# Handshake between TensorE and ScalarE for the turned MLA latents and rotary keys in PSUM banks 0 and 1

A Trainium2 kernel in raw Bass, reviewed for correctness before it was run.

## The reference

~~~python
import jax, jax.numpy as jnp
from jax import lax
import numpy as np
D_MODEL = 1024
BATCH = 1
SEQ = 256
DEPTH = 2
ROPE_THETA = 10000.0
LN_EPS = 1e-5
RMS_EPS = 1e-6
DEEPNORM_ALPHA = (2 * DEPTH) ** 0.25
DEEPNORM_BETA = (8 * DEPTH) ** -0.25
NEG_BIG = -1e30
FORCE_SCORE = 1e4
HEAD_DIM = 64
SWA_Q_HEADS = 8
SWA_KV_HEADS = 2
SWA_WINDOW = 128
NSA_Q_HEADS = 8
NSA_KV_HEADS = 2
NSA_CMP_LEN = 32
NSA_CMP_STRIDE = 16
NSA_CMP_HIDDEN = 128
NSA_SEL_LEN = 64
NSA_N_SEL = 16
NSA_WINDOW = 512
NSA_QUERY_BLOCK = 64
BAND_QUERY_BLOCK = 128
MIX0_WIDTH = (SWA_Q_HEADS + NSA_Q_HEADS) * HEAD_DIM
MIX0_SPLITS = (
    SWA_Q_HEADS * HEAD_DIM,
    SWA_KV_HEADS * HEAD_DIM,
    SWA_KV_HEADS * HEAD_DIM,
    NSA_Q_HEADS * HEAD_DIM,
    NSA_KV_HEADS * HEAD_DIM,
    NSA_KV_HEADS * HEAD_DIM,
    NSA_KV_HEADS * HEAD_DIM,
    NSA_KV_HEADS * HEAD_DIM,
    NSA_KV_HEADS * HEAD_DIM,
    NSA_KV_HEADS * HEAD_DIM,
    3 * NSA_Q_HEADS,
)
MIX0_IN = sum(MIX0_SPLITS)
MLA_HEADS = 16
MLA_NOPE = 64
MLA_ROPE = 32
MLA_V = 64
MLA_Q_LORA = 384
MLA_KV_LORA = 256
MLA_QUERY_BLOCK = 128
MLA_IN = MLA_Q_LORA + MLA_KV_LORA + MLA_ROPE
N_EXPERTS = 64
MOE_GROUPS = 8
MOE_TOPK_GROUPS = 4
MOE_TOP_K = 6
D_EXPERT = 256
D_SHARED = 256
MOE_ROUTED_SCALE = 2.5
MOE_ROW_BLOCK = 256
N_EVEN = (DEPTH + 1) // 2
N_ODD = DEPTH // 2
kernel_name = "hybrid_swa_nsa_mla_moe_deepnorm"
def _rope(x, pos):
    d = x.shape[-1]
    half = d // 2
    inv_freq = ROPE_THETA ** (-2.0 * jnp.arange(half, dtype=jnp.float32) / d)
    ang = pos.astype(jnp.float32)[:, None] * inv_freq[None, :]
    cos = jnp.cos(ang)[:, None, :].astype(x.dtype)
    sin = jnp.sin(ang)[:, None, :].astype(x.dtype)
    x1, x2 = x[..., :half], x[..., half:]
    return jnp.concatenate([x1 * cos - x2 * sin, x1 * sin + x2 * cos], axis=-1)
def _layer_norm(x, g, b):
    xf = x.astype(jnp.float32)
    mu = xf.mean(-1, keepdims=True)
    xc = xf - mu
    var = (xc * xc).mean(-1, keepdims=True)
    return (xc * lax.rsqrt(var + LN_EPS) * g.astype(jnp.float32) + b.astype(jnp.float32)).astype(x.dtype)
def _rms_norm(x, g):
    xf = x.astype(jnp.float32)
    y = xf * lax.rsqrt((xf * xf).mean(-1, keepdims=True) + RMS_EPS)
    return (y * g.astype(jnp.float32)).astype(x.dtype)
def _banded_attention(q, k, v, window, sinks):
    B, S, G, R, d = q.shape
    C = BAND_QUERY_BLOCK
    n_blk = S // C
    L = window + C
    scale = d ** -0.5
    kp = jnp.pad(k, ((0, 0), (window, 0), (0, 0), (0, 0)))
    vp = jnp.pad(v, ((0, 0), (window, 0), (0, 0), (0, 0)))
    q_blocks = q.reshape(B, n_blk, C, G, R, d).swapaxes(0, 1)
    def step(args):
        i, qb = args
        start = i * C
        kb = lax.dynamic_slice_in_dim(kp, start, L, axis=1)
        vb = lax.dynamic_slice_in_dim(vp, start, L, axis=1)
        s = jnp.einsum('bqgrd,bkgd->bgrqk', qb, kb).astype(jnp.float32) * scale
        tq = start + jnp.arange(C)
        tk = start - window + jnp.arange(L)
        diff = tq[:, None] - tk[None, :]
        mask = (diff >= 0) & (diff < window) & (tk[None, :] >= 0)
        s = jnp.where(mask, s, -jnp.inf)
        if sinks is not None:
            sink = jnp.broadcast_to(sinks.astype(jnp.float32).reshape(1, G, R, 1, 1), s.shape[:-1] + (1,))
            p = jax.nn.softmax(jnp.concatenate([sink, s], axis=-1), axis=-1)[..., 1:]
        else:
            p = jax.nn.softmax(s, axis=-1)
        return jnp.einsum('bgrqk,bkgd->bqgrd', p.astype(vb.dtype), vb)
    o = lax.map(step, (jnp.arange(n_blk), q_blocks))
    return o.swapaxes(0, 1).reshape(B, S, G, R, d)
def _causal_attention(q, k, v):
    B, S, H, dq = q.shape
    dv = v.shape[-1]
    C = MLA_QUERY_BLOCK
    n_blk = S // C
    scale = dq ** -0.5
    q_blocks = q.reshape(B, n_blk, C, H, dq).swapaxes(0, 1)
    tk = jnp.arange(S)
    def step(args):
        i, qb = args
        tq = i * C + jnp.arange(C)
        s = jnp.einsum('bqhd,bkhd->bhqk', qb, k).astype(jnp.float32) * scale
        s = jnp.where(tk[None, :] <= tq[:, None], s, -jnp.inf)
        p = jax.nn.softmax(s, axis=-1)
        return jnp.einsum('bhqk,bkhd->bqhd', p.astype(v.dtype), v)
    o = lax.map(step, (jnp.arange(n_blk), q_blocks))
    return o.swapaxes(0, 1).reshape(B, S, H, dv)
def _compress(t, pe, w1, w2):
    B, S, G, d = t.shape
    n_cmp = (S - NSA_CMP_LEN) // NSA_CMP_STRIDE + 1
    idx = np.arange(n_cmp)[:, None] * NSA_CMP_STRIDE + np.arange(NSA_CMP_LEN)[None, :]
    blk = t[:, idx] + pe[:, None, :]
    blk = blk.transpose(0, 1, 3, 2, 4).reshape(B, n_cmp, G, NSA_CMP_LEN * d)
    return jax.nn.gelu(blk @ w1) @ w2
def _nsa_cmp_sel(q, kc, vc, ks, vs):
    B, S, G, R, d = q.shape
    n_cmp = kc.shape[1]
    n_sb = S // NSA_SEL_LEN
    n_sel = min(NSA_N_SEL, n_sb)
    C = NSA_QUERY_BLOCK
    n_qb = S // C
    scale = d ** -0.5
    cs = np.arange(n_cmp) * NSA_CMP_STRIDE
    bs = np.arange(n_sb) * NSA_SEL_LEN
    ov = np.clip(np.minimum(cs[:, None] + NSA_CMP_LEN, bs[None, :] + NSA_SEL_LEN)
                 - np.maximum(cs[:, None], bs[None, :]), 0, None) / NSA_CMP_LEN
    overlap = jnp.asarray(ov, dtype=jnp.float32)
    cmp_end = jnp.asarray(cs + NSA_CMP_LEN - 1)
    ks_blk = ks.reshape(B, n_sb, NSA_SEL_LEN, G, d).transpose(0, 3, 1, 2, 4)
    vs_blk = vs.reshape(B, n_sb, NSA_SEL_LEN, G, d).transpose(0, 3, 1, 2, 4)
    bi = jnp.arange(B)[:, None, None, None]
    gi = jnp.arange(G)[None, :, None, None]
    blk_ids = jnp.arange(n_sb)
    q_blocks = q.reshape(B, n_qb, C, G, R, d).swapaxes(0, 1)
    def step(args):
        i, qb = args
        tq = i * C + jnp.arange(C)
        s_c = jnp.einsum('bqgrd,bngd->bgrqn', qb, kc).astype(jnp.float32) * scale
        mask_c = cmp_end[None, :] <= tq[:, None]
        s_c = jnp.where(mask_c, s_c, NEG_BIG)
        p_c = jnp.exp(s_c - s_c.max(-1, keepdims=True)) * mask_c
        p_c = p_c / jnp.maximum(p_c.sum(-1, keepdims=True), 1e-30)
        o_c = jnp.einsum('bgrqn,bngd->bqgrd', p_c.astype(vc.dtype), vc)
        imp = jnp.einsum('bgrqn,nm->bgqm', p_c, overlap)
        cur = tq // NSA_SEL_LEN
        forced = ((blk_ids[None, :] == 0) | (blk_ids[None, :] == cur[:, None])
                  | (blk_ids[None, :] == cur[:, None] - 1))
        future = blk_ids[None, :] * NSA_SEL_LEN > tq[:, None]
        score = jnp.where(forced, FORCE_SCORE, jnp.where(future, -1.0, imp))
        _, idx = lax.top_k(score, n_sel)
        kg = ks_blk[bi, gi, idx]
        vg = vs_blk[bi, gi, idx]
        tk = idx[..., None] * NSA_SEL_LEN + jnp.arange(NSA_SEL_LEN)
        mask_s = (tk <= tq[None, None, :, None, None])[:, :, None]
        s_s = jnp.einsum('bqgrd,bgqnld->bgrqnl', qb, kg).astype(jnp.float32) * scale
        s_s = jnp.where(mask_s, s_s, -jnp.inf)
        p_s = jax.nn.softmax(s_s.reshape(B, G, R, C, n_sel * NSA_SEL_LEN), axis=-1).reshape(s_s.shape)
        o_s = jnp.einsum('bgrqnl,bgqnld->bqgrd', p_s.astype(vg.dtype), vg)
        return o_c, o_s
    o_c, o_s = lax.map(step, (jnp.arange(n_qb), q_blocks))
    o_c = o_c.swapaxes(0, 1).reshape(B, S, G, R, d)
    o_s = o_s.swapaxes(0, 1).reshape(B, S, G, R, d)
    return o_c, o_s
def _swa_nsa_mixer(x, w_in, sinks, pe_k, w_ck1, w_ck2, pe_v, w_cv1, w_cv2, w_out):
    B, S, _ = x.shape
    pos = jnp.arange(S)
    parts = jnp.split(x @ w_in, [int(c) for c in np.cumsum(MIX0_SPLITS)[:-1]], axis=-1)
    qa, ka, va, qb, kc, vc, ksl, vsl, kw, vw, gates = parts
    heads = lambda t, h: t.reshape(B, S, h, HEAD_DIM)
    ra = SWA_Q_HEADS // SWA_KV_HEADS
    rb = NSA_Q_HEADS // NSA_KV_HEADS
    qa = _rope(heads(qa, SWA_Q_HEADS), pos).reshape(B, S, SWA_KV_HEADS, ra, HEAD_DIM)
    ka = _rope(heads(ka, SWA_KV_HEADS), pos)
    o_swa = _banded_attention(qa, ka, heads(va, SWA_KV_HEADS), SWA_WINDOW, sinks)
    qb = _rope(heads(qb, NSA_Q_HEADS), pos).reshape(B, S, NSA_KV_HEADS, rb, HEAD_DIM)
    k_cmp = _compress(heads(kc, NSA_KV_HEADS), pe_k, w_ck1, w_ck2)
    n_cmp = k_cmp.shape[1]
    k_cmp = _rope(k_cmp, jnp.arange(n_cmp) * NSA_CMP_STRIDE + NSA_CMP_LEN - 1)
    v_cmp = _compress(heads(vc, NSA_KV_HEADS), pe_v, w_cv1, w_cv2)
    k_sel = _rope(heads(ksl, NSA_KV_HEADS), pos)
    o_cmp, o_sel = _nsa_cmp_sel(qb, k_cmp, v_cmp, k_sel, heads(vsl, NSA_KV_HEADS))
    o_win = _banded_attention(qb, _rope(heads(kw, NSA_KV_HEADS), pos), heads(vw, NSA_KV_HEADS),
                              NSA_WINDOW, None)
    g = jax.nn.sigmoid(gates.astype(jnp.float32)).astype(x.dtype).reshape(B, S, 3, NSA_KV_HEADS, rb, 1)
    o_nsa = g[:, :, 0] * o_cmp + g[:, :, 1] * o_sel + g[:, :, 2] * o_win
    o = jnp.concatenate([o_swa.reshape(B, S, -1), o_nsa.reshape(B, S, -1)], axis=-1)
    return o @ w_out
def _mla_mixer(x, w_in, q_norm, kv_norm, w_uq, w_ukv, w_out):
    B, S, _ = x.shape
    pos = jnp.arange(S)
    c_q, c_kv, k_r = jnp.split(x @ w_in, [MLA_Q_LORA, MLA_Q_LORA + MLA_KV_LORA], axis=-1)
    q = (_rms_norm(c_q, q_norm) @ w_uq).reshape(B, S, MLA_HEADS, MLA_NOPE + MLA_ROPE)
    kv = (_rms_norm(c_kv, kv_norm) @ w_ukv).reshape(B, S, MLA_HEADS, MLA_NOPE + MLA_V)
    q = jnp.concatenate([q[..., :MLA_NOPE], _rope(q[..., MLA_NOPE:], pos)], axis=-1)
    k_rope = _rope(k_r.reshape(B, S, 1, MLA_ROPE), pos)
    k = jnp.concatenate([kv[..., :MLA_NOPE], jnp.broadcast_to(k_rope, (B, S, MLA_HEADS, MLA_ROPE))], axis=-1)
    o = _causal_attention(q, k, kv[..., MLA_NOPE:])
    return o.reshape(B, S, MLA_HEADS * MLA_V) @ w_out
def _moe(x, router_w, router_bias, w_gate, w_up, w_down, sh_gate, sh_up, sh_down):
    B, S, D = x.shape
    n_tok = B * S
    xf = x.reshape(n_tok, D)
    s = jax.nn.sigmoid((xf @ router_w).astype(jnp.float32))
    sb = s + router_bias.astype(jnp.float32)
    grp = sb.reshape(n_tok, MOE_GROUPS, N_EXPERTS // MOE_GROUPS)
    grp_score = lax.top_k(grp, 2)[0].sum(-1)
    _, gidx = lax.top_k(grp_score, MOE_TOPK_GROUPS)
    gmask = jnp.any(gidx[:, :, None] == jnp.arange(MOE_GROUPS)[None, None, :], axis=1)
    emask = jnp.repeat(gmask, N_EXPERTS // MOE_GROUPS, axis=1)
    _, eidx = lax.top_k(jnp.where(emask, sb, -jnp.inf), MOE_TOP_K)
    gate = jnp.take_along_axis(s, eidx, axis=1)
    gate = gate / gate.sum(-1, keepdims=True) * MOE_ROUTED_SCALE
    n_rows = n_tok * MOE_TOP_K
    flat_e = eidx.reshape(-1)
    flat_t = jnp.repeat(jnp.arange(n_tok), MOE_TOP_K)
    order = jnp.argsort(flat_e)
    e_s = flat_e[order]
    counts = jnp.bincount(flat_e, length=N_EXPERTS)
    padded = (counts + MOE_ROW_BLOCK - 1) // MOE_ROW_BLOCK * MOE_ROW_BLOCK
    starts = jnp.cumsum(counts) - counts
    pad_ends = jnp.cumsum(padded)
    pad_starts = pad_ends - padded
    dest = pad_starts[e_s] + jnp.arange(n_rows) - starts[e_s]
    n_blk = -(-(n_rows + N_EXPERTS * (MOE_ROW_BLOCK - 1)) // MOE_ROW_BLOCK)
    n_pad_rows = n_blk * MOE_ROW_BLOCK
    row_tok = jnp.zeros((n_pad_rows,), jnp.int32).at[dest].set(flat_t[order])
    row_w = jnp.zeros((n_pad_rows,), x.dtype).at[dest].set(gate.reshape(-1)[order].astype(x.dtype))
    blk_exp = jnp.minimum(jnp.searchsorted(pad_ends, jnp.arange(n_blk) * MOE_ROW_BLOCK, side='right'),
                          N_EXPERTS - 1)
    def body(acc, blk):
        tok, w, e = blk
        xb = xf[tok]
        h = jax.nn.silu(xb @ w_gate[e]) * (xb @ w_up[e])
        return acc.at[tok].add((h @ w_down[e]) * w[:, None]), None
    routed, _ = lax.scan(body, jnp.zeros_like(xf),
                         (row_tok.reshape(n_blk, MOE_ROW_BLOCK), row_w.reshape(n_blk, MOE_ROW_BLOCK), blk_exp))
    shared = (jax.nn.silu(xf @ sh_gate) * (xf @ sh_up)) @ sh_down
    return (routed + shared).reshape(B, S, D)
def setup_inputs(seed: int = 0) -> dict:
    key = jax.random.key(seed)
    keys = iter(jax.random.split(key, 40))
    def nrm(shape, scale):
        return jax.random.normal(next(keys), shape, jnp.float32) * scale
    d = D_MODEL
    return {
        'x': nrm((BATCH, SEQ, d), 1.0),
        'swa_nsa_w_in': nrm((N_EVEN, d, MIX0_IN), d ** -0.5),
        'swa_sinks': nrm((N_EVEN, SWA_Q_HEADS), 1.0),
        'nsa_cmp_pe_k': nrm((N_EVEN, NSA_CMP_LEN, HEAD_DIM), 0.5),
        'nsa_cmp_k_w1': nrm((N_EVEN, NSA_CMP_LEN * HEAD_DIM, NSA_CMP_HIDDEN), (NSA_CMP_LEN * HEAD_DIM) ** -0.5),
        'nsa_cmp_k_w2': nrm((N_EVEN, NSA_CMP_HIDDEN, HEAD_DIM), NSA_CMP_HIDDEN ** -0.5),
        'nsa_cmp_pe_v': nrm((N_EVEN, NSA_CMP_LEN, HEAD_DIM), 0.5),
        'nsa_cmp_v_w1': nrm((N_EVEN, NSA_CMP_LEN * HEAD_DIM, NSA_CMP_HIDDEN), (NSA_CMP_LEN * HEAD_DIM) ** -0.5),
        'nsa_cmp_v_w2': nrm((N_EVEN, NSA_CMP_HIDDEN, HEAD_DIM), NSA_CMP_HIDDEN ** -0.5),
        'swa_nsa_w_out': nrm((N_EVEN, MIX0_WIDTH, d), MIX0_WIDTH ** -0.5 * DEEPNORM_BETA),
        'mla_w_in': nrm((N_ODD, d, MLA_IN), d ** -0.5),
        'mla_q_norm': 1.0 + nrm((N_ODD, MLA_Q_LORA), 0.01),
        'mla_kv_norm': 1.0 + nrm((N_ODD, MLA_KV_LORA), 0.01),
        'mla_w_uq': nrm((N_ODD, MLA_Q_LORA, MLA_HEADS * (MLA_NOPE + MLA_ROPE)), MLA_Q_LORA ** -0.5),
        'mla_w_ukv': nrm((N_ODD, MLA_KV_LORA, MLA_HEADS * (MLA_NOPE + MLA_V)), MLA_KV_LORA ** -0.5),
        'mla_w_out': nrm((N_ODD, MLA_HEADS * MLA_V, d), (MLA_HEADS * MLA_V) ** -0.5 * DEEPNORM_BETA),
        'ln_mix_g': 1.0 + nrm((DEPTH, d), 0.01),
        'ln_mix_b': nrm((DEPTH, d), 0.01),
        'ln_ffn_g': 1.0 + nrm((DEPTH, d), 0.01),
        'ln_ffn_b': nrm((DEPTH, d), 0.01),
        'router_w': nrm((DEPTH, d, N_EXPERTS), d ** -0.5),
        'router_bias': nrm((DEPTH, N_EXPERTS), 0.01),
        'expert_w_gate': nrm((DEPTH, N_EXPERTS, d, D_EXPERT), d ** -0.5),
        'expert_w_up': nrm((DEPTH, N_EXPERTS, d, D_EXPERT), d ** -0.5),
        'expert_w_down': nrm((DEPTH, N_EXPERTS, D_EXPERT, d), D_EXPERT ** -0.5 * DEEPNORM_BETA),
        'shared_w_gate': nrm((DEPTH, d, D_SHARED), d ** -0.5),
        'shared_w_up': nrm((DEPTH, d, D_SHARED), d ** -0.5),
        'shared_w_down': nrm((DEPTH, D_SHARED, d), D_SHARED ** -0.5 * DEEPNORM_BETA),
    }
def reference(x, swa_nsa_w_in, swa_sinks, nsa_cmp_pe_k, nsa_cmp_k_w1, nsa_cmp_k_w2, nsa_cmp_pe_v,
              nsa_cmp_v_w1, nsa_cmp_v_w2, swa_nsa_w_out, mla_w_in, mla_q_norm, mla_kv_norm, mla_w_uq,
              mla_w_ukv, mla_w_out, ln_mix_g, ln_mix_b, ln_ffn_g, ln_ffn_b, router_w, router_bias,
              expert_w_gate, expert_w_up, expert_w_down, shared_w_gate, shared_w_up, shared_w_down):
    for layer in range(DEPTH):
        j = layer // 2
        if layer % 2 == 0:
            h = _swa_nsa_mixer(x, swa_nsa_w_in[j], swa_sinks[j], nsa_cmp_pe_k[j], nsa_cmp_k_w1[j],
                               nsa_cmp_k_w2[j], nsa_cmp_pe_v[j], nsa_cmp_v_w1[j], nsa_cmp_v_w2[j],
                               swa_nsa_w_out[j])
        else:
            h = _mla_mixer(x, mla_w_in[j], mla_q_norm[j], mla_kv_norm[j], mla_w_uq[j], mla_w_ukv[j],
                           mla_w_out[j])
        x = _layer_norm(DEEPNORM_ALPHA * x + h, ln_mix_g[layer], ln_mix_b[layer])
        f = _moe(x, router_w[layer], router_bias[layer], expert_w_gate[layer], expert_w_up[layer],
                 expert_w_down[layer], shared_w_gate[layer], shared_w_up[layer], shared_w_down[layer])
        x = _layer_norm(DEEPNORM_ALPHA * x + f, ln_ffn_g[layer], ln_ffn_b[layer])
    return x
_drawn_inputs = setup_inputs
def setup_inputs(seed=0):
    import zlib
    import numpy as np
    out = dict(_drawn_inputs(seed))
    spreads = {}
    factors = {'swa_sinks': 2.91, 'mla_q_norm': 7.863, 'mla_kv_norm': 8.0}
    for name, (base, spread) in spreads.items():
        noise = np.random.default_rng([zlib.crc32(name.encode()), seed]).standard_normal(out[name].shape)
        drawn = base * np.exp(spread * noise) if base else spread * noise
        out[name] = __import__('jax').numpy.asarray(drawn.astype(out[name].dtype))
    for name, factor in factors.items():
        out[name] = (out[name] * factor).astype(out[name].dtype)
    return out
~~~

## The kernel before

This version failed with a data race:

~~~text
PsumBankConflict: PSUM bank conflict (core 0): Activation READ(psum0) and the earlier PE WRITE(psum0) both use PSUM bank 1, partitions 0-31, and nothing orders them: the earlier instruction is PE instruction #2142 and engine Activation is only synchronized with PE instructions through #2141. Two engines may not access one 2048-byte PSUM bank within the same 32-partition quadrant at the same time, reads included and whether or not their bytes overlap (here partitions 0-31 on PE and 0-127 on Activation): the bank is one single-ported RAM per partition and the hardware does not arbitrate. On trn2 the NEFF runs to completion and NRT reports TRAINIUM_NC_ERROR_TYPE_PSUM_COLLISION (NRT_EXEC_COMPLETED_WITH_ERR, code 1004), a colliding read can return corrupted data and a colliding Activation or DVE write is mostly dropped; measured for every pairing of a PE write, an Activation read or write and a DVE read or write in one block, clean across quadrants and across banks. Order the two with a semaphore wait, or put them on different banks. (neuron-cc's scheduler fences such pairs, in a pass concourse does not run; Tile serializes the accesses to each PSUM bank.)
[cut]
~~~

Parts that the change does not touch are left out, as marked.

~~~python
from contextlib import ExitStack
import numpy as np
import concourse.bass as bass
from concourse import mybir
F32 = mybir.dt.float32
F32R = mybir.dt.float32r
U32 = mybir.dt.uint32
ALU = mybir.AluOpType
ACT = mybir.ActivationFunctionType
AX_X = mybir.AxisListType.X
P = 128
S, D = 256, 1024
TC = S // P
KC = D // P
HD, HALF = 64, 32
G, R = 2, 4
MIX0 = (512, 128, 128, 512, 128, 128, 128, 128, 128, 128, 24)
COL = [int(c) for c in np.cumsum((0,) + MIX0)]
(C_QA, C_KA, C_VA, C_QB, C_KC, C_VC, C_KS, C_VS, C_KW, C_VW, C_GT) = COL[:11]
IN0 = COL[11]
NGATE = MIX0[10]
CMP_LEN, CMP_STRIDE, CMP_HID = 32, 16, 128
NCMP = (S - CMP_LEN) // CMP_STRIDE + 1
WINDOW = 128
MH, NOPE, ROPE, MV = 16, 64, 32, 64
DQK = NOPE + ROPE
QL, KVL = 384, 256
IN1 = QL + KVL + ROPE
NE, NG, EPG, TOPG, TOPK, DE = 64, 8, 8, 4, 6, 256
ROUTED_SCALE = 2.5
LN_EPS, RMS_EPS = 1e-5, 1e-6
ALPHA = (2 * 2) ** 0.25
THETA = 10000.0
NEG = -1e30
LOWEST, PICKED = -3e38, 3e38
GELU_C = 2.0 * float(np.sqrt(2.0 / np.pi))
NSLOT = 4
NPAIR = NSLOT // 2
GE = 8
GP = GE // 2
SLOT = 3 * D * DE // P
K_ID, K_CAUSAL, K_SWA, K_COS, K_SIN = 0, 128, 384, 640, 768
K_COS1, K_SIN1, K_CCOS, K_CSIN, K_CADD, K_CMUL = 896, 960, 1024, 1088, 1152, 1182
K_SUM, K_GSUM = 1212, 1276
NCONST = 1300
CAP = 64
WIN = CAP // TC
M_BEFORE, M_ONES, M_IOTA, M_TOK, M_PASS = 0, 128, 256, 576, 578
NMOEC = 581
GROUPS = NE // GE
SHARED_DOWN = 2
KEPT_ROUND = SHARED_DOWN * 2 + 1
KEPT = KEPT_ROUND * 4 + 3
# ... lines 54 to 61 left out
def constants():
# ... lines 63 to 66 left out
    c[:, K_SUM:K_SUM + 64] = np.tile(np.eye(64), (2, 1))
    c[:, K_GSUM:K_GSUM + NGATE] = np.tile(np.eye(32)[:, 32 - NGATE:], (4, 1))
# ... lines 69 to 71 left out
    def table(pos, d):
        inv = np.float32(THETA) ** (np.float32(-2.0) * np.arange(d // 2, dtype=np.float32) / np.float32(d))
        ang = pos.astype(np.float32)[:, None] * inv.astype(np.float32)[None, :]
        return np.tile(np.cos(ang), 2), np.tile(np.sin(ang), 2)
# ... lines 76 to 90 left out
BOTH = dict(
# ... lines 92 to 95 left out
EACH = ["pick_dve", "slots_pe", "gates_dve", "gather_pe", "xhi_act", "xlo_dve", "xg_act", "xg_dve",
        "gu_pe", "silu_act", "h_dve", "spread_dve", "ht_pe", "ht_act", "down_pe", "ya_act", "yd_dve", "half_pe", "comb_pe"] + [f"{part}{k}_in" for part in ("gu", "dn") for k in range(NPAIR)]
SEMS = (
# ... lines 99 to 101 left out
    + ["proj_pe0", "proj_act0", "proj_dve0", "rope_dve0", "hsum_act", "proj_pe1", "proj_act1",
# ... lines 103 to 105 left out
       "sink_dve", "win1_in", "wuq_in", "wukv_in",
       "var_dve", "root_pool", "power_pool", "rms_dve", "cnt_pe", "cnt_act", "fill_pe", "fill_act",
       "krope_dve", "krt_pe", "krt_act", "qrope_dve", "kfull_dve", "dve_chain", "out_done"]
)
def bass_hybrid_block(nc, x, w_in0, sinks, pe_k, ck1, ck2, pe_v, cv1, cv2, w_out0, w_in1, q_norm,
# ... lines 111 to 113 left out
    with ctx:
        def sb(name, cols):
            return ctx.enter_context(nc.sbuf_tensor(name, [P, cols], F32))
        sem = {n: ctx.enter_context(nc.semaphore(n)) for n in SEMS}
# ... lines 118 to 132 left out
        PS = [ctx.enter_context(nc.psum_tensor(f"psum{i}", [P, 1024], F32)) for i in range(4)]
        BANK = [PS[i // 2][:, 512 * (i % 2):512 * (i % 2) + 512] for i in range(8)]
# ... lines 135 to 163 left out
        NB = 11
# ... lines 165 to 199 left out
        RMS_PARTS = ((0, QL), (QL, QL + KVL))
# ... lines 201 to 242 left out
        more_groups = ctx.enter_context(nc.sbuf_tensor("more_groups", [P, 1], U32))
        ACC = (PS[2], PS[3])
# ... lines 245 to 262 left out
        FILLS = 30
        FILL_BANK = (BANK[2], BANK[3], BANK[5])
        UNITS = [[unit0(n) for n in range(12)], [unit1(n) for n in range(8)]]
        EARLY = 4
# ... lines 267 to 351 left out
        WIN_PARTS = (1, 2, 2, 3)
# ... lines 353 to 435 left out
                    for j in range(2):
                        o = g * 256 + j * P
                        pe.matmul(BANK[6 + tc][:, o:o + P], vbd[g][:, 2 * j:2 * j + 2, :].rearrange("p j d -> p (j d)"),
                                  cpt[:, tc * 2 + g, :], start=tc == 1 and g == 0 and j == 0, stop=False)
        def pe_compressed_values(pe):
            pe.wait_ge(sem["gelu_dve"], 1)
            pe.wait_ge(sem["gates_act"], 2)
            for g in range(G):
                mm = pe.matmul(BANK[2][0:NCMP, 128 + g * HD:128 + (g + 1) * HD], hidw[5][:, g * NCMP:(g + 1) * NCMP],
                               cw2[0], start=True, stop=True)
            mm.then_inc(sem["kv2_pe"], 1)
            for g in range(G):
                mm = pe.matmul(BANK[3][0:NCMP, 384 + g * HD:384 + (g + 1) * HD], hidw[5][:, 32 + g * NCMP:32 + (g + 1) * NCMP],
                               cw2[1], start=True, stop=True)
            mm.then_inc(sem["gates_pe"], 1)
        HEADS = ((0, 1), (2, 3), (4,), (5, 6), (7, 8), (9, 10))
        HEAD_BANK = [BANK[b] for b in (0, 1, 4, 4, 5, 4)]
        def pe_heads(pe, u):
            for i, b in enumerate(HEADS[u]):
                for tc in range(TC):
                    o = i * S + tc * P
                    mm = pe.transpose(HEAD_BANK[u][:, o:o + P], rope[:, tc, b * P:(b + 1) * P], ident)
            mm.then_inc(sem["qk_pe"], 1)
        def pe_compressed_scores(pe):
            pe.wait_ge(sem["kcn_dve"], 1)
            pe.transpose(BANK[2][:, 0:NCMP], kcn[0:NCMP, :], ident[0:NCMP, 0:NCMP]).then_inc(sem["kct_pe"], 1)
            pe.wait_ge(sem["kct_dve"], 1)
            for j in range(R):
                for tc in range(TC):
                    o = 256 + tc * P + j * 32
                    mm = pe.matmul(BANK[2][:, o:o + G * NCMP], qkt[:, 5 + j, tc * P:(tc + 1) * P], kcmpt, start=True, stop=True)
            mm.then_inc(sem["csc_pe"], 1)
        def pe_scores(pe, L, u):
            U = UNITS[L][u]
            if L == 0:
                read = {0: None, 1: None, 2: 1, 3: 2, 4: 3, 5: 3, 6: 4, 7: 5, 8: 7, 9: None, 10: 8, 11: 9}[u]
            else:
                read = {0: None, 1: None, 2: 0, 3: 1, 4: 3, 5: None, 6: 5, 7: 6}[u]
                pe.wait_ge(sem["kfull_dve"], U["qc"] + 1)
                pe.wait_ge(sem["fill_act"], (8, 11, 15, 18, 22, FILLS, FILLS, FILLS)[u])
            if read is not None and read >= 0:
                pe.wait_ge(sem["max_dve"], L * BOTH["max_dve"] + 2 * read + 1)
            if L == 0 and u == 9:
                pe.wait_ge(sem["cpt_act"], 1)
                pe.wait_ge(sem["csub_dve"], 1)
            w = (U["qc"] + 1) * P
            sc = v(score_room(L, u)[:, 0:R * w], j=R, k=w)
            for j in range(R):
                mm = pe.matmul(sc[:, j, :], U["q"][j], U["k"][j], start=True, stop=True)
            mm.then_inc(sem["score_pe"], 1)
        def pe_values(pe, L, u):
            U = UNITS[L][u]
            pe.wait_ge(sem["ptr_act"], L * BOTH["ptr_act"] + u + 1)
            w = (U["qc"] + 1) * P
            pt = v(turned_probs(L, u)[:, 0:R * w], j=R, k=w)
            if L:
                if u >= 4:
                    pe.wait_ge(sem["o_dve"], BOTH["o_dve"] + u // 2 - 1)
                ob = v(BANK[6 + u // 2 % 2][:, u % 2 * 256:u % 2 * 256 + 256], j=2, q=P)
                for j, c in ((2 * jj + odd, c) for jj in range(R // 2) for c in range(U["qc"] + 1) for odd in range(2)):
                    mm = pe.matmul(ob[HD * (j % 2):HD * (j % 2) + HD, j // 2, :], U["v"][c][j],
                                   pt[:, j, c * P:(c + 1) * P], start=c == 0, stop=c == U["qc"])
            else:
                if u == 2:
                    pe.wait_ge(sem["pet_act"], 1)
                if u == EARLY:
                    pe.wait_ge(sem["o_dve"], 1)
                ob = v(BANK[6 + U["qc"]][:, U["g"] * 256:U["g"] * 256 + 256], j=2, q=P)
                for c in range(U["qc"] + 1):
                    for odd in range(2):
                        first = c == 0 and (U["branch"] == 0 or u == EARLY)
                        last = c == U["qc"] and (U["branch"] == 0 or U["branch"] == 2 and U["g"] == G - 1)
                        mm = pe.matmul(ob[HD * odd:HD * odd + HD, :, :], U["v"][c],
                                       pt[:, odd:R:2, c * P:(c + 1) * P], start=first, stop=last)
            mm.then_inc(sem["pv_pe"], 1)
        def pe_turn_probs(pe, L, u):
            U = UNITS[L][u]
            pe.wait_ge(sem["norm_dve"], L * BOTH["norm_dve"] + u + 1)
            if u >= 1:
                pe.wait_ge(sem["ptr_act"], L * BOTH["ptr_act"] + u)
            w = (U["qc"] + 1) * P
            s = v(probs(L, u)[:, 0:R * w], j=R, k=w)
            if L and u == 4:
                pe.wait_ge(sem["fill_act"], FILLS)
            po = v(PS[2][:, 0:R * w], j=R, k=w)
            for j in range(R):
                for c in range(U["qc"] + 1):
                    mm = pe.transpose(po[:, j, c * P:(c + 1) * P], s[:, j, c * P:(c + 1) * P], ident)
            mm.then_inc(sem["ptr_pe"], 1)
        def pe_q(pe, k, tc, n):
            pe.wait_ge(sem["cnt_act"], 2 * tc + 1)
            pe.wait_ge(sem["wuq_in"], 16)
            if k >= 3:
                pe.wait_ge(sem["fill_act"], k - 2)
            for c in range(3):
                mm = pe.matmul(FILL_BANK[k % 3], ct1[:, c, tc * P:(tc + 1) * P], uq[:, c, n * 512:(n + 1) * 512],
                               start=c == 0, stop=c == 2)
            mm.then_inc(sem["fill_pe"], 1)
        def pe_kv(pe, k, tc, n):
            pe.wait_ge(sem["cnt_act"], 2 * tc + 2)
            pe.wait_ge(sem["wukv_in"], 16)
            pe.wait_ge(sem["fill_act"], k - 2)
            for c in range(2):
                mm = pe.matmul(FILL_BANK[k % 3], ct1[:, 3 + c, tc * P:(tc + 1) * P], ukv[:, c, n * 512:(n + 1) * 512],
                               start=c == 0, stop=c == 1)
            mm.then_inc(sem["fill_pe"], 1)
        def pe_turn_keys(pe, k, tc, hg, kv):
            pe.wait_ge(sem["fill_act"], max(k - 2, kv + 1))
            for i in range(4):
                h = 4 * hg + i
                mm = pe.transpose(FILL_BANK[k % 3][0:NOPE, i * P:(i + 1) * P], kv1[:, tc, h * 128:h * 128 + NOPE], ident)
            mm.then_inc(sem["fill_pe"], 1)
        def pe_turn_queries(pe, k, tc, hg):
            pe.wait_ge(sem["qrope_dve"], tc + 1)
            pe.wait_ge(sem["fill_act"], k - 2)
            for i in range(4):
                h = 4 * hg + i
                mm = pe.transpose(FILL_BANK[k % 3][0:DQK, i * P:(i + 1) * P], qn1[:, tc, h * DQK:(h + 1) * DQK], ident)
            mm.then_inc(sem["fill_pe"], 1)
        def pe_turn_latent(pe, tc):
            pe.wait_ge(sem["rms_dve"], tc + 1)
            if tc:
                pe.wait_ge(sem["cnt_act"], 2)
                pe.wait_ge(sem["krt_act"], 1)
            for c in range(5):
                if c < 3:
                    src = c1[:, tc, c:c + 3 * P - 2:3]
                else:
                    src = c1[:, tc, QL + c - 3:QL + c - 3 + 2 * P - 1:2]
                mm = pe.transpose(BANK[c // 4][:, c % 4 * P:(c % 4 + 1) * P], src, ident)
                if c >= 3:
                    mm.then_inc(sem["cnt_pe"], 1)
            pe.wait_ge(sem["krope_dve"], tc + 1)
            pe.transpose(BANK[1][0:ROPE, P:2 * P], c1[:, tc, QL + KVL:IN1], ident).then_inc(sem["krt_pe"], 1)
        OUT = (PS[0], PS[3])
        def pe_out_part(pe, L, tc, steps_):
            for i in steps_:
                half, c = i // KC, i % KC
                mm = pe.matmul(OUT[tc][:, half * 512:(half + 1) * 512], attot[L][:, c, tc * P:(tc + 1) * P],
                               wout[:, c, half * 512:(half + 1) * 512], start=c == 0, stop=c == KC - 1)
                if c == KC - 1:
                    mm.then_inc(sem["out_pe"], 1)
        def pe_logits(pe, L, tc):
            r = v(rw[:, :], c=KC, e=NE)
            pe.wait_ge(sem["router_in"], L * BOTH["router_in"] + 32)
            columns_ready(pe, 1 + 2 * L, tc)
            for c in range(KC):
                mm = pe.matmul(BANK[0][:, tc * NE:(tc + 1) * NE], xcol[:, c, tc * P:(tc + 1) * P], r[:, c, :],
                               start=c == 0, stop=c == KC - 1)
            if tc == TC - 1:
                mm.then_inc(sem["logit_pe"], 1)
        SHARED_BANK, TURN_BANK = (BANK[4], BANK[5]), BANK[6]
        def pe_shared_up(pe, L, tc, chunks):
            gu = v(shared_up, m=2, c=KC, f=DE)
            pe.wait_ge(sem["shared_in"], BOTH["shared_in"] * (L + 1))
            for c in chunks:
                mm = pe.matmul(v(SHARED_BANK[tc], m=2, f=DE), xcol[:, c, tc * P:(tc + 1) * P], gu[:, :, c, :],
                               start=c == 0, stop=c == KC - 1)
            if c == KC - 1:
                mm.then_inc(sem["sgu_pe"], 1)
        def pe_rank(pe, L):
            pe.wait_ge(sem["sel_dve"], L + 1)
            pe.wait_ge(sem["xt_dve"], 2 + 2 * L)
            pe.wait_ge(sem["moec_in"], 16 * (L + 1))
            before, ones = mcon[:, M_BEFORE:M_BEFORE + P], mcon[:, M_ONES:M_ONES + P]
            for tc in range(TC):
                pe.matmul(BANK[3][:, tc * NE:(tc + 1) * NE], before, sel[:, tc, :], start=True, stop=True)
                mm = pe.matmul(BANK[3][:, (TC + tc) * NE:(TC + tc + 1) * NE], ones, sel[:, tc, :], start=True, stop=True)
            mm.then_inc(sem["rank_pe"], 1)
        def pe_shared_turns(pe, L):
            pe.wait_ge(sem[f"lnmix_dve"], TC * (L + 1))
            for tc in range(TC):
                pe.wait_ge(sem["sh_dve"], TC * L + tc + 1)
                for c in range(2):
                    mm = pe.transpose(TURN_BANK[:, tc * 256 + c * P:tc * 256 + (c + 1) * P], ssg[tc][:, c:c + 2 * P - 1:2], ident)
            mm.then_inc(sem["sht_pe"], 1)
        def pe_shared_down(pe, L, tc):
            pe.wait_ge(sem["shdown_in"], BOTH["shdown_in"] * (L + 1))
            pe.wait_ge(sem["sht_act"], TC * (L + 1))
            dn = v(shared_down, c=DE // P, d=D)
            for half in range(2):
                for c in range(2):
                    pe.matmul(ACC[tc][:, half * 512:(half + 1) * 512], sht[tc][:, c, :],
                              dn[:, c, half * 512:(half + 1) * 512], start=False, stop=False)
        def groups(eng, L, group):
            group(0, False, False)
            eng.wait_ge(sem["groups_dve"], L + 1)
            n_groups = pass_groups(eng)
            with eng.Fori(1, SHARED_DOWN) as i:
                group(i, False, False)
            group(SHARED_DOWN, False, False)
            with eng.Fori(SHARED_DOWN + 1, n_groups - 1) as i:
                group(i, False, True)
            group(n_groups - 1, True, True)
            return n_groups
        def shared_step(i, j, step):
            return isinstance(i, int) and i == step and j == 2
        def pe_gather(pe, L, i, p=None):
            pe.wait_ge(sem[f"pick_dve{L}"], i + 1)
            if p is None:
                pe.wait_ge(sem[f"xlo_dve{L}"], 2)
                pe.wait_ge(sem["blank_pool"], L + 1)
            else:
                pe.wait_ge(sem[f"ya_act{L}"], p)
                pe.wait_ge(sem[f"yd_dve{L}"], p)
            for c in range(KC):
                if c >= 3:
                    before = c - 3
                    pe.wait_ge(sem[f"{'xg_dve' if before % 2 else 'xg_act'}{L}"], i * 4 + before // 2 + 1)
                if p is None and c == 4:
                    pe.wait_ge(sem[f"xlo_dve{L}"], 3)
                if p is not None and c == 2:
                    pe.wait_ge(sem[f"h_dve{L}"], p + 1)
                got = BANK[c % 3].rearrange("p (e u s) -> p e u s", e=GE, u=TC)
                for tc in range(TC):
                    for part in (xhi, xlo):
                        mm = pe.matmul(got[:, :, tc, :], part[:, tc, c, :], onehot[:, tc, :, tc, :],
                                       start=part is xhi, stop=part is xlo)
                mm.then_inc(sem[f"gather_pe{L}"], 1)
        def pe_slots(pe, L, i, p=None):
            if p is None:
                pe.wait_ge(sem["table_dve"], L + 1)
                pe.wait_ge(sem["groups_dve"], L + 1)
            else:
                pe.wait_ge(sem[f"ht_act{L}"], p)
            for j in range(GP):
                for tc in range(TC):
                    mm = pe.matmul(BANK[3][:, 6 * j:6 * j + 6],
                                   onehot[:, tc, 2 * j:2 * j + 2, :, :].rearrange("p e u s -> p (e u s)"),
                                   table[:, tc, bass.ds((i * GE + 2 * j) % NE, 2), :], start=tc == 0, stop=tc == TC - 1)
            mm.then_inc(sem[f"slots_pe{L}"], 1)
        def kept(i, j):
            return isinstance(i, int) and i == SHARED_DOWN and j == GP - 1
        def missing(i, j, beyond):
            return int((beyond and j % NPAIR == 1) or kept(i, j))
        def pe_gate_up(pe, L, i, j, beyond):
            p, turn = i * GP + j, i * (GP // NPAIR) + j // NPAIR
            stored = [slot[j % NPAIR * 2 + e] for e in range(2)]
            if kept(i, j):
                stored[1] = keep
                pe.wait_ge(sem["keep_gu_in"], BOTH["keep_gu_in"] * (L + 1))
            halves = 64 if j % NPAIR == 0 and not (isinstance(turn, int) and turn == 0) else 0
            pe.wait_ge(sem[f"gu{j % NPAIR}_in{L}"], (turn + 1) * 64 + halves - 32 * missing(i, j, beyond))
            first = isinstance(p, int) and p == 0
            if j == 0 and not first:
                pe.wait_ge(sem[f"xg_act{L}"], (i + 1) * 4)
                pe.wait_ge(sem[f"xg_dve{L}"], (i + 1) * 4)
            if first:
                pe.wait_ge(sem[f"xg_act{L}"], 2)
                pe.wait_ge(sem[f"xg_dve{L}"], 3)
            else:
                pe.wait_ge(sem[f"h_dve{L}"], p)
            for c in range(KC):
                if first:
                    pe.wait_ge(sem[f"{'xg_dve' if c % 2 else 'xg_act'}{L}"], c // 2 + 1)
                for e in range(2):
                    mm = pe.matmul(BANK[2][CAP * e:CAP * e + CAP, :], xg[:, c, 2 * j + e, :],
                                   expert(stored[e])[0][:, c], start=c == 0, stop=c == KC - 1)
                    if c % 4 == 3:
                        mm.then_inc(sem[f"gu_pe{L}"], 1)
        def pe_down(pe, L, i, j, last, beyond):
# ... lines 697 to 1026 left out
        def act_exp(act, L, u):
            U = UNITS[L][u]
# ... lines 1029 to 1036 left out
                act.wait_ge(sem["sink_dve"], u + 2)
                e4 = esink[:, u * R:(u + 1) * R]
                ins = nc.scalar.activation(e4, e4, ACT.Exp)
            ins.then_inc(sem["exp_act"], 1)
        def act_turned(act, L, u):
            w = (UNITS[L][u]["qc"] + 1) * P
            act.wait_ge(sem["ptr_pe"], L * BOTH["ptr_pe"] + u + 1)
            if u >= 1:
                act.wait_ge(sem["pv_pe"], L * BOTH["pv_pe"] + u)
            nc.scalar.copy(turned_probs(L, u)[:, 0:R * w], PS[2][:, 0:R * w]).then_inc(sem["ptr_act"], 1)
        def act_logits(act, L):
            act.wait_ge(sem["logit_pe"], L * BOTH["logit_pe"] + 1)
            nc.scalar.activation(rs, v(BANK[0][:, 0:TC * NE], t=TC, e=NE), ACT.Exp, scale=-1.0).then_inc(sem["sig_act"], 1)
        def act_moe(act, L):
            def shared_silu(tc):
                act.wait_ge(sem["sgu_pe"], TC * L + tc + 1)
                nc.scalar.activation(ssg[tc], SHARED_BANK[tc][:, 0:DE], ACT.Silu).then_inc(sem["ssilu_act"], 1)
            def shared_turned():
                act.wait_ge(sem["sht_pe"], L + 1)
                for tc in range(TC):
                    nc.scalar.copy(sht[tc], v(TURN_BANK[:, tc * 256:tc * 256 + 256], c=2, t=P)).then_inc(sem["sht_act"], 1)
            def x_gathered(i):
                for c in range(0, KC, 2):
                    act.wait_ge(sem[f"gather_pe{L}"], i * KC + c + 1)
                    nc.scalar.copy(xg[:, c, :, :], v(BANK[c % 3], e=GE, s=CAP)).then_inc(sem[f"xg_act{L}"], 1)
            def y_high(p):
                act.wait_ge(sem[f"down_pe{L}"], (p + 1) * 2)
                if not isinstance(p, int) or p:
                    act.wait_ge(sem[f"comb_pe{L}"], p)
                nc.scalar.copy(yhi, PS[0][:, :]).then_inc(sem[f"ya_act{L}"], 1)
            def silu(p):
                act.wait_ge(sem[f"gu_pe{L}"], (p + 1) * 4)
                if not isinstance(p, int) or p:
                    act.wait_ge(sem[f"h_dve{L}"], p)
                nc.scalar.activation(sg, BANK[2][:, 0:DE], ACT.Silu).then_inc(sem[f"silu_act{L}"], 1)
            def turned(p):
                act.wait_ge(sem[f"ht_pe{L}"], p + 1)
                if not isinstance(p, int) or p:
                    act.wait_ge(sem[f"down_pe{L}"], p * 2)
                nc.scalar.copy(ht, v(BANK[3][:, 0:2 * P], c=2, t=P)).then_inc(sem[f"ht_act{L}"], 1)
            for tc in range(TC):
                shared_silu(tc)
            x_gathered(0)
            shared_turned()
            def group(i, last, beyond):
                for j in range(GP):
                    p = i * GP + j
                    silu(p)
                    if j == GP - 1 and not last:
                        x_gathered(i + 1)
                    turned(p)
                    y_high(p)
            groups(act, L, group)
        @block.scalar
        def _(act):
            act_columns(act, 0)
            hv = [v(h, k=2, n=32)[:, :, 0:G * NCMP] for h in hidw]
            def part(n):
                act.wait_ge(sem["proj_pe0"], 2 * n + 1)
                nc.scalar.copy(qkv[:, 0, n * 512:(n + 1) * 512], part_bank(n, 0)).then_inc(sem["proj_act0"], 1)
            def heads(u):
                act.wait_ge(sem["qk_pe"], u + 1)
                b, w = HEADS[u][0], len(HEADS[u])
                nc.scalar.copy(qkt[:, b:b + w, :], v(HEAD_BANK[u][:, 0:w * S], b=w, t=S)).then_inc(sem["qk_act"], 1)
            part(0)
            part(1)
            for u in range(3):
                heads(u)
            part(2)
            act_exp(act, 0, 0)
            act_exp(act, 0, 1)
            act_turned(act, 0, 0)
            for i in range(2):
                act.wait_ge(sem["kcv_pe"], i + 1)
                nc.scalar.copy(kcv[0:HD, 2 * i:2 * i + 2, :], v(BANK[2 + i][0:HD, :], g=G, t=S)).then_inc(sem["kcv_act"], 1)
            act.wait_ge(sem["pet_pe"], 1)
            nc.scalar.copy(pet[0:HD, :, :], v(BANK[7][0:HD, 0:2 * CMP_LEN], k=2, l=CMP_LEN)).then_inc(sem["pet_act"], 1)
            act_exp(act, 0, 2)
            act_turned(act, 0, 1)
            act_exp(act, 0, 3)
            act_turned(act, 0, 2)
            part(3)
            act_turned(act, 0, 3)
            act.wait_ge(sem["hid_pe"], 1)
            nc.scalar.copy(hsum, BANK[2][:, 384:512]).then_inc(sem["hsum_act"], 1)
            heads(3)
            act.wait_ge(sem["hid_pe"], 2)
            nc.scalar.copy(hv[0], v(BANK[2][:, 0:64], k=2, n=32)[:, :, 0:G * NCMP]).then_inc(sem["hid_act"], 1)
            heads(4)
            act.wait_ge(sem["gates_pe"], 1)
            nc.scalar.copy(gate_cols, BANK[3][:, 0:S]).then_inc(sem["gates_act"], 1)
            heads(5)
            act.wait_ge(sem["gates_pe"], 2)
            nc.scalar.activation(v(gates, t=TC, n=NGATE), v(BANK[3][:, 256:320], t=TC, n=32)[:, :, 0:NGATE], ACT.Exp, scale=-1.0)\
                .then_inc(sem["gates_act"], 1)
            act.wait_ge(sem["gin_dve"], 1)
            nc.scalar.activation(hv[3], hv[2], ACT.Exp, scale=-GELU_C).then_inc(sem["gexp_act"], 1)
            act_exp(act, 0, 4)
            act_exp(act, 0, 5)
            act.wait_ge(sem["zero_pool"], 2)
            act.wait_ge(sem["gates_pe"], 3)
            for g in range(G):
                for j in range(R):
                    ins = nc.scalar.copy(vbd[g][32 * j:32 * j + NCMP, j, :], BANK[3][0:NCMP, 384 + g * HD:384 + (g + 1) * HD])
            ins.then_inc(sem["vbd_act"], 1)
            act_turned(act, 0, 4)
            act_exp(act, 0, 6)
            act_turned(act, 0, 5)
            act_exp(act, 0, 7)
            act.wait_ge(sem["csub_dve"], 1)
            nc.scalar.activation(cs[:, :, :, 0:NCMP], cs[:, :, :, 0:NCMP], ACT.Exp).then_inc(sem["cexp_act"], 1)
            act_turned(act, 0, 6)
            act_exp(act, 0, 8)
            act.wait_ge(sem["cpt_pe"], 1)
            nc.scalar.copy(cpt, v(BANK[3], u=4, q=P)).then_inc(sem["cpt_act"], 1)
            act_turned(act, 0, 7)
            for u in range(9, 12):
                act_exp(act, 0, u)
                act_turned(act, 0, u - 1)
            act_turned(act, 0, 11)
            act_mixed(act, 0)
            act_columns(act, 2)
            def latent(tc):
                act.wait_ge(sem["proj_pe1"], 2 * tc + 2)
                for i, (a, b) in enumerate(RMS_PARTS):
                    ins = nc.scalar.activation(squares[:, tc * (QL + KVL) + a:tc * (QL + KVL) + b], PS[2 + tc][:, a:b],
                                               ACT.Square, accum_out=ssq[:, 2 * tc + i:2 * tc + i + 1])
                ins.then_inc(sem["proj_act1"], 1)
                nc.scalar.copy(c1[:, tc, :], PS[2 + tc][:, 0:IN1]).then_inc(sem["proj_act1"], 1)
            def latent_turned(tc):
                act.wait_ge(sem["cnt_pe"], 2 * tc + 1)
                nc.scalar.copy(ct1[:, 0:4, tc * P:(tc + 1) * P], v(BANK[0], c=4, t=P)).then_inc(sem["cnt_act"], 1)
                act.wait_ge(sem["cnt_pe"], 2 * tc + 2)
                nc.scalar.copy(ct1[:, 4, tc * P:(tc + 1) * P], BANK[1][:, 0:P]).then_inc(sem["cnt_act"], 1)
                act.wait_ge(sem["krt_pe"], tc + 1)
                nc.scalar.copy(krt[:, tc * P:(tc + 1) * P], BANK[1][0:ROPE, P:2 * P]).then_inc(sem["krt_act"], 1)
            def q_out(k, tc, n):
                act.wait_ge(sem["fill_pe"], k + 1)
                nc.scalar.copy(qn1[:, tc, n * 512:(n + 1) * 512], FILL_BANK[k % 3]).then_inc(sem["fill_act"], 1)
            def kv_out(k, tc, n):
                act.wait_ge(sem["fill_pe"], k + 1)
                nc.scalar.copy(kv1[:, tc, n * 512:(n + 1) * 512], FILL_BANK[k % 3]).then_inc(sem["fill_act"], 1)
            def keys_turned(k, tc, hg):
                act.wait_ge(sem["fill_pe"], k + 1)
                nc.scalar.copy(kt1[0:NOPE, 4 * hg:4 * hg + 4, tc * P:(tc + 1) * P],
                               v(FILL_BANK[k % 3][0:NOPE, :], h=4, t=P)).then_inc(sem["fill_act"], 1)
            def queries_turned(k, tc, hg):
                act.wait_ge(sem["fill_pe"], k + 1)
                nc.scalar.copy(qt1[0:DQK, 4 * hg:4 * hg + 4, tc * P:(tc + 1) * P],
                               v(FILL_BANK[k % 3][0:DQK, :], h=4, t=P)).then_inc(sem["fill_act"], 1)
            latent(0)
            latent_turned(0)
            latent(1)
            q_out(0, 0, 0)
            q_out(1, 0, 1)
            q_out(2, 0, 2)
            kv_out(3, 0, 0)
            latent_turned(1)
            kv_out(4, 0, 1)
            keys_turned(5, 0, 0)
            kv_out(6, 0, 2)
            queries_turned(7, 0, 0)
            keys_turned(8, 0, 1)
            kv_out(9, 0, 3)
            queries_turned(10, 0, 1)
            act_exp(act, 1, 0)
            q_out(11, 1, 0)
            act_exp(act, 1, 1)
            q_out(12, 1, 1)
            keys_turned(13, 0, 2)
            queries_turned(14, 0, 2)
            act_turned(act, 1, 0)
            act_exp(act, 1, 2)
            q_out(15, 1, 2)
            act_turned(act, 1, 1)
            keys_turned(16, 0, 3)
            queries_turned(17, 0, 3)
            kv_out(18, 1, 0)
            act_exp(act, 1, 3)
            kv_out(19, 1, 1)
            act_turned(act, 1, 2)
            keys_turned(20, 1, 0)
            queries_turned(21, 1, 0)
            kv_out(22, 1, 2)
            act_turned(act, 1, 3)
            keys_turned(23, 1, 1)
            queries_turned(24, 1, 1)
            kv_out(25, 1, 3)
            keys_turned(26, 1, 2)
            queries_turned(27, 1, 2)
            keys_turned(28, 1, 3)
            queries_turned(29, 1, 3)
            act_exp(act, 1, 4)
            act_exp(act, 1, 5)
            act_turned(act, 1, 4)
            act_exp(act, 1, 6)
            act_turned(act, 1, 5)
            act_exp(act, 1, 7)
            act_turned(act, 1, 6)
            act_turned(act, 1, 7)
            act_mixed(act, 1)
        @block.gpsimd
        def _(pool):
            pool.memset(power, -0.5).then_inc(sem["power_pool"], 1)
            pool.memset(kcmpt, 0.0).then_inc(sem["power_pool"], 1)
            pool.wait_ge(sem["hid_pe"], 1)
            pool.memset(last[:, 0:512], 0.0).then_inc(sem["zero_pool"], 1)
            pool.memset(last[:, 768:768 + 512], 0.0).then_inc(sem["zero_pool"], 1)
            pool.wait_ge(sem["power_pool"], 1)
            def blank(L):
                pool.wait_ge(sem["logit_pe"], L + 1)
                for tc in range(TC):
                    ins = pool.memset(onehot[:, tc, :, 1 - tc, :].bitcast(F32), 0.0)
                ins.then_inc(sem["blank_pool"], 1)
            def roots(a, b, n=1):
                for i in range(a, b):
                    pool.wait_ge(sem["var_dve"], i + 1)
                    pool.tensor_tensor(root[:, 0:n], var[:, 0:n], power[:, 0:n], ALU.pow).then_inc(sem["root_pool"], 1)
            roots(0, 2)
            blank(0)
            roots(2, 4)
            roots(4, 6, 2)
            roots(6, 8)
            blank(1)
            roots(8, 10)
        @block.vector
        def _(dve):
            chain = [0]
            def link(ins):
                chain[0] += 1
                ins.then_inc(sem["dve_chain"], 1)
                dve.wait_ge(sem["dve_chain"], chain[0])
            marks = {}
            def mark(ins, name):
                ins.then_inc(sem[name], 1)
                marks[name] = marks.get(name, 0) + 1
            def settle(name):
                dve.wait_ge(sem[name], marks[name])
            V = nc.vector
            def columns(st):
                dve.wait_ge(sem["xt_pe"], 4 * st + 4)
                mark(V.tensor_copy(xcol[:, 4:8, P:2 * P], v(BANK[3], c=4, t=P)), "xt_dve")
            def bc(ap, shape):
                return ap.to_broadcast(shape)
            def apply_rope(src, dsts, cos, sin, heads, half, done=None):
                d = 2 * half
                n = heads * d
                t = v(tmp[:, 0:n], h=heads, d=d)
                u = v(tmp[:, 640:640 + n], h=heads, d=d)
                pr = src.shape[0]
                t, u = t[0:pr], u[0:pr]
                cb = cos[:, None, :].to_broadcast([pr, heads, d])
                sbc = sin[:, None, :].to_broadcast([pr, heads, d])
                V.tensor_tensor(t, src, cb, ALU.mult)
                link(V.tensor_tensor(u, src, sbc, ALU.mult))
                ins = None
                for a, b, (o1, o2), view in dsts:
                    V.tensor_tensor(o1, view(t[:, a:b, 0:half]), view(u[:, a:b, half:d]), ALU.subtract)
                    ins = V.tensor_tensor(o2, view(t[:, a:b, half:d]), view(u[:, a:b, 0:half]), ALU.add)
                    if b < heads or done is None:
                        link(ins)
                if done is not None:
                    mark(ins, done)
                    settle(done)
            roots = [0]
# ... lines 1302 to 1341 left out
            def soften(L, u):
                U = UNITS[L][u]
# ... lines 1344 to 1670 left out
            U = UNITS[1]
# ... lines 1672 to 1703 left out
_INS = ['x', 'swa_nsa_w_in', 'swa_sinks', 'nsa_cmp_pe_k', 'nsa_cmp_k_w1', 'nsa_cmp_k_w2', 'nsa_cmp_pe_v',
# ... lines 1705 to 1707 left out
def kernel(**inputs):
# ... lines 1709 to 1712 left out
    for name in _INS + ["constants", "mixture_constants"]:
# ... lines 1714 to 1720 left out
        args.append(nc.dram_tensor(f"in_{name}", a.shape, mybir.dt.from_np(a.dtype), kind="ExternalInput").ap())
    out = nc.dram_tensor("out_0", (1, S, D), F32, kind="ExternalOutput").ap()
# ... lines 1723 to 1726 left out
~~~

## The change

The second layer transposes each token half's five normalised latent chunks, and then its roped key, into PSUM banks 0 and 1, and ScalarE evacuates them into `ct1` and `krt`. `cnt_pe` now reports only the four chunks in bank 0. The last transpose into bank 1, the roped key's, raises `krt_pe`. ScalarE waits for that before taking either piece of bank 1, so the fifth chunk and the key are both read after TensorE has left the bank.

~~~diff
--- before.py
+++ after.py
@@ -562,9 +562,9 @@
                     src = c1[:, tc, c:c + 3 * P - 2:3]
                 else:
                     src = c1[:, tc, QL + c - 3:QL + c - 3 + 2 * P - 1:2]
                 mm = pe.transpose(BANK[c // 4][:, c % 4 * P:(c % 4 + 1) * P], src, ident)
-                if c >= 3:
+                if c == 3:
                     mm.then_inc(sem["cnt_pe"], 1)
             pe.wait_ge(sem["krope_dve"], tc + 1)
             pe.transpose(BANK[1][0:ROPE, P:2 * P], c1[:, tc, QL + KVL:IN1], ident).then_inc(sem["krt_pe"], 1)
         OUT = (PS[0], PS[3])
@@ -1163,13 +1163,12 @@
                                                ACT.Square, accum_out=ssq[:, 2 * tc + i:2 * tc + i + 1])
                 ins.then_inc(sem["proj_act1"], 1)
                 nc.scalar.copy(c1[:, tc, :], PS[2 + tc][:, 0:IN1]).then_inc(sem["proj_act1"], 1)
             def latent_turned(tc):
-                act.wait_ge(sem["cnt_pe"], 2 * tc + 1)
+                act.wait_ge(sem["cnt_pe"], tc + 1)
                 nc.scalar.copy(ct1[:, 0:4, tc * P:(tc + 1) * P], v(BANK[0], c=4, t=P)).then_inc(sem["cnt_act"], 1)
-                act.wait_ge(sem["cnt_pe"], 2 * tc + 2)
+                act.wait_ge(sem["krt_pe"], tc + 1)
                 nc.scalar.copy(ct1[:, 4, tc * P:(tc + 1) * P], BANK[1][:, 0:P]).then_inc(sem["cnt_act"], 1)
-                act.wait_ge(sem["krt_pe"], tc + 1)
                 nc.scalar.copy(krt[:, tc * P:(tc + 1) * P], BANK[1][0:ROPE, P:2 * P]).then_inc(sem["krt_act"], 1)
             def q_out(k, tc, n):
                 act.wait_ge(sem["fill_pe"], k + 1)
                 nc.scalar.copy(qn1[:, tc, n * 512:(n + 1) * 512], FILL_BANK[k % 3]).then_inc(sem["fill_act"], 1)
~~~

## The check

The check is the build for the chip, then a run in the instruction-level simulator with its race detector on. The run must end, and the outputs must be finite and agree with the reference within bounds. The ways it can end:

A. it passes
B. a data race: two accesses to the same memory (SBUF, PSUM or DRAM) that nothing orders, a PSUM bank conflict among them
C. a semaphore race: a wait that different increments can meet, or an increment or clear that is not ordered with a wait and can change what the wait sees
D. deadlock or hang: instructions wait on each other for ever, whether the build finds the cycle, the simulator stops, or the run times out
E. NaN or inf turns up in an output or on the way
F. wrong values: finite, but they differ from the reference by more than the check allows
G. a read of memory that was never written or still holds another tile's data, or an access out of bounds
H. the build refuses the kernel: no space, an operand or instruction that the hardware rules do not allow, or a check of the builder such as low-precision accumulation
I. the chip stops the program with an error

## The review, before the run

**The reported race.** Chunk `c == 4` goes to `BANK[1][:, 0:P]` and the roped key to `BANK[1][0:ROPE, P:2 * P]`. These are different bytes of one bank, both touching partitions 0-31. The Trainium skill's PSUM page makes bank × quadrant the unit of conflict, reads included, so disjoint columns do not help. ScalarE previously copied chunk 4 once chunk 4 itself had signalled, one TensorE instruction before the key transpose. That matches #2141 and #2142 in the report.

Now `act.wait_ge(sem["krt_pe"], tc + 1)` stands before both reads of bank 1. `krt_pe` rides on the last write to that bank, and TensorE completes in order, so chunk 4 is covered too. Closed.

**Bank 0.** Chunks 0 to 3 have `c // 4 == 0`. The increment at `c == 3` follows the last write there, and ScalarE waits for `tc + 1`. TensorE may write chunk 4 or the key during this copy, but those land in bank 1. Safe.

**Second trip.** Before rewriting either bank, tc=1 waits for `cnt_act >= 2` and `krt_act >= 1`. tc=0 gives exactly two `cnt_act` and one `krt_act`, the last on the final read of bank 1. Safe.

**Counts.**
- `cnt_pe` reaches 1 then 2, against waits of 1 and 2.
- `krt_pe` is the same. The tc=1 increments cannot run ahead, because of the two waits above.
- `cnt_act` is still 1, 2, 3, 4. `pe_q` needs `2 * tc + 1` for chunks 0-2, and `pe_kv` needs `2 * tc + 2` for chunks 3-4. Both are right.
- A hidden wait on the old `cnt_pe` total of 4 would hang. VectorE has no evident reason to wait on it.

**Deadlock.** The second `cnt_act` now also depends on `krope_dve`. TensorE already stopped at `krope_dve` inside the same function, and ScalarE already needed `krt_pe` before leaving `latent_turned`. A new cycle would need VectorE to wait for that `cnt_act` before roping the key, yet the visible consumers of `ct1` are TensorE matmuls that wait on `cnt_act`. Unlikely.

**SBUF reads.** The strided sources cover columns 0-383 and 384-639 of `c1`. The roped key is columns 640-671. No overlap.

**Later users of the banks.**
- Score unit 0 waits for `fill_act >= 8`. `latent_turned(1)` stands before `kv_out(4)`, so fill 5 already proves banks 0 and 1 were read.
- Fill k uses bank k%3 of (2, 3, 5) and waits for `fill_act >= k - 2`. Fill 2 takes bank 5 after `latent(0)` has read PS[2], proved by `cnt_act`.
- Units 0-3 turn probabilities in bank 4 only. Unit 4 needs bank 5 too and waits for `FILLS`.
- Score thresholds 8, 11, 15, 18 and 22 each cover that unit's key and query fills. For unit 4, query fill 21 gives 22.
- Values units 4-7 reuse banks 6 and 7 after `o_dve`, apparently counted per pair. `u // 2 - 1` gives 1, 1, 2, 2, which fits.

**Initialisation and numerics.** `ct1` and `krt` get the same shapes and data as before, and no arithmetic or dtype changes. The key read covers only partitions 0-31, which the transpose wrote.

**Least trusted place.** The previous run stopped at this conflict, so the rest of layer 1 is unproven under the bank check. The weakest point is where `pe_out_part` reuses PS[0] while later units are still being scored, along with VectorE's reads of banks 6 and 7. Their waits lie in omitted code. The visible waits follow bank boundaries consistently, and the layer-0 MoE code, which layer 1 shares, had already run through.

Chances: A 0.64, B 0.20, C 0.02, D 0.04, E 0.01, F 0.06, G 0.01, H 0.01, I 0.01.

Forecast: A

## The result

The version passed the check. It also gave the right result on a Trainium2 chip.

## Why

**The pair that raced.** The earlier run reports TensorE writing bank 1 on partitions 0-31 and ScalarE reading it on partitions 0-127, with nothing ordering them. In the code shown, the bank 1 write limited to 32 partitions is the roped key's transpose into `BANK[1][0:ROPE, P:2 * P]`. The read over all partitions is the chunk 4 copy from `BANK[1][:, 0:P]`. The key's own copy reads only `0:ROPE`, so it is not that reader.

In the earlier version `if c >= 3:` let chunk 4 raise `cnt_pe`, and ScalarE then read bank 1 while the key's transpose could still be writing it. The report says ScalarE was synchronised only through the TensorE instruction just before the write. Disjoint columns did not help, because the report counts the whole bank within a quadrant.

**What orders it now.** `act.wait_ge(sem["krt_pe"], tc + 1)` stands before both copies out of bank 1. `krt_pe` is raised by the last TensorE write to that bank in the trip. Matmuls complete in program order, so chunk 4 has landed too.

**Bank 0.** Chunks 0 to 3 give `c // 4 == 0`, and the increment at `c == 3` is on the last of them. ScalarE may copy bank 0 while TensorE fills bank 1, since the two are different banks.

**The counts.** With `if c == 3:`, `cnt_pe` ends the two trips at 1 and 2, and the wait is now `tc + 1`. Two half-made edits would have been wrong; neither was run.
- Keeping the waits `2 * tc + 1` and `2 * tc + 2` with one increment per trip would leave ScalarE waiting for a value never reached.
- Keeping two increments per trip with a wait of `tc + 1` would let the first trip's chunk 4 satisfy the second trip's wait for 2. ScalarE could then read bank 0 while TensorE rewrote it.

**Reuse on the second trip.** Before its first transpose TensorE executes `pe.wait_ge(sem["cnt_act"], 2)` and `pe.wait_ge(sem["krt_act"], 1)`. The first trip raises `cnt_act` twice and `krt_act` once, the latter on the last read of bank 1. `krt_pe` therefore cannot reach 2 before the first trip's reads are done.

**No new cycle.** In TensorE's order the chunks come first, then the wait on `krope_dve`, then the key's transpose. In ScalarE's order the bank 0 copy comes first, then the wait on `krt_pe`, then the two bank 1 copies. ScalarE thus waits for TensorE, which waits for VectorE's roped key. The second `cnt_act` now also depends on that key. A cycle would need VectorE to wait, directly or through another engine, for that increment before roping, and the run ended.

**Consumers.** `cnt_act` still reaches 4. The query matmuls wait for `2 * tc + 1` and read chunks 0 to 2. The key-value matmuls wait for `2 * tc + 2` and read chunks 3 and 4. The data and arithmetic are unchanged.

**Not settled.** The printed report does not say which of the two trips raced. Most of VectorE's code, the layer 1 call order on TensorE and `score_room` lie in omitted lines; only the passing run speaks for them. What the later chunk 4 copy costs in time is not shown.

## On a chip

A simulator pass is not a proof that every pair of accesses that can meet on silicon is ordered, and an unordered pair matters there: the Trainium skill's PSUM page says that the hardware does not arbitrate, and that near the edge of an overlap colliding reads can return wrong data without an error. Here the kernel also gave the right result on a Trainium2 chip, which is evidence for that chip's timing and not a proof for all timings.

## The review in hindsight

The forecast was right. The step that decided it was "`krt_pe` rides on the last write to that bank, and TensorE completes in order, so chunk 4 is covered too." It names the one increment that covers both pieces of bank 1. The count check on `cnt_pe`, 1 then 2 against waits of 1 and 2, closed another way this edit could have failed.

One step was thinner than it needed to be. "That matches #2141 and #2142 in the report" rests on adjacency, and no instructions were counted. The report held firmer evidence: partitions 0-31 on TensorE and 0-127 on ScalarE, which in the code shown point to the key's transpose and the chunk 4 copy.

The 0.20 kept for a further race was reasonable, since the earlier run had failed at this conflict and much of the later layer 1 code lay in omitted lines.

## What to carry to other kernels

When two products share one PSUM bank and quadrant and the later write does not itself wait for the earlier product's read, let the reader of either wait for the last write to the bank, even if its own columns were finished earlier. When a semaphore's increments per trip change, recompute every wait on it for every trip: too few increments can hang the reader, and too many can let an earlier trip satisfy a later wait. Check also that the writer's next trip waits until every read of the bank is done, and that the last write does not itself depend on the reader it holds back.
